# A change to a kernel

A Trainium2 kernel in raw Bass. Each change is traced through the code before it is run; then its result is given, and at the end why.

## The inputs

From the reference program:

~~~python
D_MODEL = 1024
BATCH = 1
SEQ = 1024
DEPTH = 1
DEC_BATCH = 8
DEC_SEQ = 1
PAST_LEN = 512
PAGE_SIZE = 128
N_HEADS = 8
HEAD_DIM = 64
D_ATTN = N_HEADS * HEAD_DIM
D_CONV = D_MODEL - D_ATTN
N_IDX_HEADS = 8
IDX_DIM = 64
TOPK_MAX = 256
CONV_WIDTH = 31
FFN_CONV_WIDTH = 3
D_FF = 2816
N_MEM = 256
MEM_HEADS = 4
MEM_HEAD_DIM = 64
D_MEM_ATTN = MEM_HEADS * MEM_HEAD_DIM
REL_BUCKETS = 32
REL_MAX_DIST = 128
Q_BLOCK = 128
D_IN = 3 * D_ATTN + N_IDX_HEADS * IDX_DIM + IDX_DIM + N_IDX_HEADS + 2 * D_CONV
RMS_EPS = 1e-6
LN_EPS = 1e-5
NEG_INF = -1e30
kernel_name = "hymba_dsa_conformer_convffn_decode_step"
~~~

The reference program's inputs, by name, type and shape:

~~~text
x_prompt: float32 [1, 1024, 1024]
x_sample: float32 [8, 1, 1024]
mem_prompt: float32 [1, 256, 1024]
cache_k: float32 [1, 40, 128, 8, 64]
cache_v: float32 [1, 40, 128, 8, 64]
cache_idx_k: float32 [1, 40, 128, 64]
page_table: int32 [8, 4]
cache_conv: float32 [1, 8, 30, 512]
cache_ffn: float32 [1, 8, 2, 5632]
cache_mem_k: float32 [1, 8, 256, 4, 64]
cache_mem_v: float32 [1, 8, 256, 4, 64]
rel_bias: float32 [32, 8]
norm_mix: float32 [1, 1024]
w_in: float32 [1, 1024, 3144]
conv_dw: float32 [1, 31, 512]
conv_db: float32 [1, 512]
conv_ln_g: float32 [1, 512]
conv_ln_b: float32 [1, 512]
w_o: float32 [1, 1024, 1024]
norm_mem_q: float32 [1, 1024]
norm_mem_kv: float32 [1, 1024]
w_cq: float32 [1, 1024, 256]
w_ckv: float32 [1, 1024, 512]
w_co: float32 [1, 256, 1024]
norm_ffn: float32 [1, 1024]
w_up: float32 [1, 1024, 5632]
ffn_dw: float32 [1, 3, 5632]
ffn_db: float32 [1, 5632]
w_down: float32 [1, 2816, 1024]
norm_final: float32 [1024]
~~~

## The kernel

This version passes the check below. Parts that the changes do not touch are left out, as marked.

~~~python
from contextlib import ExitStack
import numpy as np
import concourse.bass as bass
from concourse import mybir
F32 = mybir.dt.float32
F32R = mybir.dt.float32r
I32 = mybir.dt.int32
ALU = mybir.AluOpType
ACT = mybir.ActivationFunctionType
AX = mybir.AxisListType
P = 128
D = 1024
KT = D // P
S = 1024
NB = S // P
DB = 8
T = S + DB
CH = T // 3
NH = 8
DH = 64
DA = NH * DH
CT = DA // P
PAST = 512
NPG = PAST // P
TOPK = 256
TOPK_S = (PAST + 1) // 4
CW = 31
HALO = CW - 1
NM = 256
MH = 4
DFF = 2816
FT = DFF // P
NG = FT // 2
REPLACED = -3.4e38
CAUSAL = -3.0e38
NEG = -1e30
TAKEN = -3.35e38
NIN = 25
RMS_EPS, LN_EPS = 1e-6, 1e-5
R8 = 8 ** -0.5
def bucket(n):
    n = max(n, 0)
    if n < 16:
        return n
    return min(16 + int(np.float32(np.log(np.float32(n) / 16) / np.log(8.0) * 16)), 31)
def constants():
    toep = np.zeros((32, 384), np.float32)
# ... lines 48 to 54 left out
    same = (np.arange(64)[:, None] // 8 == np.arange(8)[None, :]).astype(np.float32)
    return {
        "c_ident": np.eye(P, dtype=np.float32), "c_toep": toep, "c_samp": samp, "c_causal": causal,
        "c_same": same, "c_sameT": np.ascontiguousarray(same.T),
    }
class Chain:
    def __init__(self, eng, sem):
        self.eng, self.sem, self.n = eng, sem, 0
    def link(self, ins):
        ins.then_inc(self.sem, 1)
        self.n = self.n + 1
        self.eng.wait_ge(self.sem, self.n)
def order_of_w_in():
    steps = [("slot", j) for j in range(5)] + [("ki", 0)]
    idx = [("idx", b) for b in range(2, NB)]
    for m in range(4):
        steps += [("slot", 5 + m), ("ktok", m)] + idx[:2]
        idx = idx[2:]
    for m in range(4):
        steps += [("slot", 9 + m), ("vtok", m)]
    steps += [("slot", 13 + m) for m in range(4)]
    steps += [("slot", 17 + m) for m in range(8)] + [("ctok", 0)]
    return steps
def aux_before(what, i=0):
    n = 0
    for kind, j in order_of_w_in():
        if (kind, j) == (what, i):
            return n
        n += {"slot": 0, "ki": 3, "ktok": 3, "vtok": 3, "ctok": 4}.get(kind, 8 * (1 + (j > 3)))
    return n
IN_SLOTS = ([("qi", m, 1536 + m * P, P) for m in range(4)] + [("kw", 0, 2048, 72)]
            + [("k", m, 512 + m * P, P) for m in range(4)] + [("v", m, 1024 + m * P, P) for m in range(4)]
            + [("q", m, m * P, P) for m in range(4)]
            + [x for m in range(4) for x in (("ga", m, 2120 + m * P, P), ("gb", m, 2632 + m * P, P))])
SLOT_CKV, SLOT_IN = 0, 4
SLOT_O = SLOT_IN + NIN
SLOT_CQ = SLOT_O + 8
SLOT_CO = SLOT_CQ + 2
SLOT_F = SLOT_CO + 2
SLOTS = SLOT_F + 6 * NG
def ffn_slot(r):
    if r < 4:
        return "up", 0, r
    if r >= 6 * NG - 2:
        return "down", NG - 1, r - (6 * NG - 2)
    g, q = divmod(r - 4, 6)
    return ("up", g + 1, q) if q < 4 else ("down", g, q - 4)
def up_tile(g, q):
    return 2 * g + q // 2 + (q % 2) * FT
def units_of(j):
    if j < SLOT_IN:
        return 1
    if j < SLOT_CO:
        return 3
    if j < SLOT_F:
        return 12
    r = j - SLOT_F
    if r < 4:
        return 3
    return 12 if r >= 6 * NG - 2 or (r - 4) % 6 >= 4 else 3
UNITS_TO = [sum(units_of(i) for i in range(j)) for j in range(SLOTS + 1)]
FFN0 = UNITS_TO[SLOT_F]
DOWN_END = [UNITS_TO[SLOT_F + r + 1] for r in range(6 * NG) if ffn_slot(r)[0] == "down" and ffn_slot(r)[2] == 1]
RES_AT = {1: 6, 2: 6 + 24, 3: 6 + 48 + 24 * NG - 24}
IDX_EXT = {b: P * (b + 1) for b in range(2, NB)}
IDX_AT = {b: sum(IDX_EXT[i] for i in range(2, b)) for b in range(2, NB)}
IDX_UNITS = [(b, h, f, min(512, IDX_EXT[b] - 512 * f)) for b in range(2, NB) for h in range(NH)
             for f in range(-(-IDX_EXT[b] // 512))]
IDX_AUX = [aux_before("idx", b) + sum(1 for x in IDX_UNITS[:n] if x[0] == b) + 1 for n, (b, _, _, _) in enumerate(IDX_UNITS)]
AUX_IN = aux_before("end")
ITEMS = [(b, h) for b in range(NB) for h in range(NH)]
N_ITEMS, N_LATE, N_PAGES = len(ITEMS), sum(1 for b, _ in ITEMS if b >= 4), DB * NPG
def build(nc, a, o):
    ctx = ExitStack()
    base = (nc.sbuf_base + 63) // 64 * 64
    class Region:
        def __init__(self, start, size):
            self.start, self.end, self.at = start, start + size, start
        def take(self, name, shape, dt=F32):
            n = int(np.prod(shape[1:])) * 4
            t = nc.alloc_sbuf_tensor_at(name, shape, dt, offset=self.at)
            self.at += (n + 31) // 32 * 32
            assert self.at <= self.end, (name, self.at - self.start, self.end - self.start)
            return t
        def again(self, skip=0):
            return Region(self.start + skip, self.end - self.start - skip)
    XB = KT * T * 4
    rc = Region(base, 14496)
    rw = Region(rc.end, 6 * 4096)
    rh = Region(rw.end, 2 * XB)
    rx = Region(rh.end, XB)
    rz = Region(rx.end, nc.sbuf_usable_end - rx.end)
    rxz = Region(rx.start, rz.end - rx.start)
    def sem(name):
        return ctx.enter_context(nc.semaphore(name))
    ident = rc.take("ident", [P, P])
    ones = rc.take("ones", [P, P])
    causal = rc.take("causal", [P, P])
    same = rc.take("same", [64, 8])
    sameT = rc.take("sameT", [8, 64])
    ptab = rc.take("ptab", [1, DB * NPG], I32)
    vec = rc.take("vec", [P, 52])
    cw = rc.take("cw", [P, CW * CT])
# ... lines 158 to 160 left out
    s8 = rc.take("s8", [P, 8])
# ... lines 162 to 170 left out
    ps = ctx.enter_context(nc.psum_tensor("ps", [P, 8, 512], F32))
# ... lines 172 to 196 left out
    rbt = rn.take("rbt", [32, NH])
    toep = rn.take("toep", [32, 384])
# ... lines 199 to 203 left out
    sc = r.take("sc", [P, sum(IDX_EXT.values())])
    u = r.take("u", [P, CT, HALO + S])
    kw = r.take("kw", [72, T])
    ki2 = r.take("ki2", [P, T])
    us = r.take("us", [P, CT, DB, CW])
    ksm = r.take("ksm", [DB, 2, DA])
    mid = r.at - rxz.start
    ga = r.take("ga", [P, T])
    gb = [r.take(f"gb{i}", [P, CH]) for i in range(2)]
    rr = [r.take(f"rr{i}", [P, 512]) for i in range(2)]
    kit = r.again(r.at - r.start).take("kit", [P, NB, DH])
    vT1 = r.take("vT1", [P, T])
    ks = [r.take(f"ks{i}", [P, NB, P]) for i in range(2)]
    r = rxz.again(mid)
    cpt = r.take("cpt", [HALO, DA])
    cst = r.take("cst", [DB, DA])
    r = rxz.again(mid + 4 * T + 8 * CH)
    ccr = r.take("ccr", [4 * HALO, 2, DA])
    kism = rc.take("kism", [DB, DH])
    rl = rh.again(XB + 4 * T * 4)
    y = rl.take("conv_sum", [P, CT, T])
    r = rxz.again(mid)
    lq = [r.take(f"ln_sq{i}", [P, T]) for i in range(2)]
    lr = r.take("ln_rstd", [P, T])
    lh = [r.take(f"ln_h{i}", [P, T]) for i in range(2)]
# ... lines 229 to 241 left out
    KEYS = PAST + 1
# ... lines 243 to 295 left out
    x_spill = nc.dram_tensor("x_spill", [P, KT * T], F32).ap()
    toep_d = nc.dram_tensor("toep_d", [P, NH * 384], F32).ap()
# ... lines 298 to 302 left out
    w_hi, w_lo, g_done = sem("w_hi"), sem("w_lo"), sem("g_done")
# ... lines 304 to 309 left out
    m_sq, m_ss, m_var, m_rstd, m_h, m_hi, m_lo = (sem("m_" + x) for x in ("sq", "ss", "var", "rstd", "h", "hi", "lo"))
    ckv_c, mkv_t, mkv_c = sem("ckv_c"), sem("mkv_t"), sem("mkv_c")
    mem_out = sem("mem_out")
    NPAR = 19
    in_c, aux_t, aux_c, ki_dup, ki_out = sem("in_c"), sem("aux_t"), sem("aux_c"), sem("ki_dup"), sem("ki_out")
    idx_c, gb_ok, u_ok = sem("idx_c"), sem("gb_ok"), sem("u_ok")
    kv_out = [sem(f"kv_out{i}") for i in range(2)]
    ksm_out, cc_in, conv_out = sem("ksm_out"), sem("cc_in"), sem("conv_out")
    tap, y_ok, ln_s, ln_c, ln_sq, ln_ss = (sem(x) for x in ("tap", "y_ok", "ln_s", "ln_c", "ln_sq", "ln_ss"))
    ln_var, ln_rstd, ln_h, ln_act, ln_hi, ln_lo = (sem(x) for x in ("ln_var", "ln_rstd", "ln_h", "ln_act", "ln_hi", "ln_lo"))
# ... lines 320 to 323 left out
    A = a
# ... lines 325 to 338 left out
    def pair(n):
        return ps[:, 2 * (n % 2):2 * (n % 2) + 2, :].rearrange("p a n -> p (a n)")
    def late(n):
        return sum(1 for b, _ in ITEMS[:n] if b >= 4)
    def slot_source(j):
        raw = wr[j % 2]
        tile8 = raw[:, :].rearrange("p (k n) -> p k n", n=P)
        tile2 = raw[:, :].rearrange("p (k n) -> p k n", n=512)
        rows = lambda w: w[0].rearrange("(k p) n -> p k n", p=P)
        if j < SLOT_IN:
            return rows(A["w_ckv"])[:, :, j * P:(j + 1) * P], tile8
        if j < SLOT_O:
            _, _, c0, n = IN_SLOTS[j - SLOT_IN]
            return rows(A["w_in"])[:, :, c0:c0 + n], tile8[:, :, 0:n]
        if j < SLOT_CQ:
            m = j - SLOT_O
            return rows(A["w_o"])[:, :, m * P:(m + 1) * P], tile8
        if j < SLOT_CO:
            m = j - SLOT_CQ
            return rows(A["w_cq"])[:, :, m * P:(m + 1) * P], tile8
        if j >= SLOT_F:
            kind, g, q = ffn_slot(j - SLOT_F)
            if kind == "up":
                m = up_tile(g, q)
                return rows(A["w_up"])[:, :, m * P:(m + 1) * P], tile8
            down = A["w_down"][0, 2 * P * g:2 * P * (g + 1), :].rearrange("(k p) n -> p k n", p=P)
            return down[:, :, q * 512:(q + 1) * 512], tile2
        m = j - SLOT_CO
        return rows(A["w_co"])[:, :, m * 512:(m + 1) * 512], tile2
    def w8(w, j):
        return w[j % 2][:, :].rearrange("p (k n) -> p k n", n=P)
    @block.sync
    def _(sp):
        sp.dma_start(xs[:, 0:4, :], A["x_prompt"][0, 0:512, :].rearrange("(t p) d -> p t d", p=P)).then_inc(x_in, 16)
        for t, src in ((ident, "c_ident"), (causal, "c_causal"), (same, "c_same"), (sameT, "c_sameT"),
                       (rbt, "rel_bias"), (toep, "c_toep")):
            sp.dma_start(t[:, :], A[src]).then_inc(par_in, 16)
        for i, n in enumerate(("norm_mix", "norm_mem_q", "norm_mem_kv", "norm_ffn")):
            sp.dma_start(prm[8 * i:8 * i + 8, :], A[n][0].rearrange("(r c) -> r c", c=P)).then_inc(par_in, 16)
# ... lines 378 to 389 left out
        sp.dma_start(x_spill, xT[:, :, :].rearrange("p k t -> p (k t)")).then_inc(spilled, 16)
        def load(j):
            if j >= 2:
                sp.wait_ge(w_lo, j - 1)
            src, dst = slot_source(j)
            sp.dma_start(dst, src).then_inc(w_raw[j % 2], 16)
        for j in range(SLOT_O):
            load(j)
        sp.wait_ge(idx_c, len(IDX_UNITS))
        sp.dma_start(ccr[:, :, :], A["cache_conv"][0].rearrange("(g b) j c -> (b j) g c", g=2)).then_inc(cc_in, 16)
        sp.dma_start(o["conv_sample"][0, :, 0:HALO - 1, :], A["cache_conv"][0, :, 1:HALO, :]).then_inc(conv_out, 16)
        load(SLOT_O)
        load(SLOT_O + 1)
        sp.wait_ge(ln_lo, CT)
        toeplitz = bass.AP(toep_d.tensor, P - 1, [[NH * 384 - 1, P], [384, NH], [1, 2 * P]])
        sp.dma_start(bt[:, :, :], toeplitz).then_inc(bt_in, 16)
# ... lines 406 to 408 left out
        sp.wait_ge(aT_lo, NB)
        sp.dma_start(srb1[:, :], A["rel_bias"]).then_inc(srb_in, 16)
        sp.dma_start(samp[:, :], A["c_samp"]).then_inc(srb_in, 16)
        def page(i):
            return sp.value_load(ptab[0:1, i:i + 1], min_val=0, max_val=A["cache_k"].shape[1] - 1)
        for i in range(DB * NPG):
            sp.dma_start(kip[:, i, :], A["cache_idx_k"][0, bass.ds(page(i), 1)].rearrange("a p d -> p (a d)")).then_inc(kip_in, 16)
        for i in range(DB * NPG):
            if i >= 4:
                sp.wait_ge(sk_t, i - 3)
            sp.dma_start(kpg[i % 4][:, :], A["cache_k"][0, bass.ds(page(i), 1)].rearrange("a p h d -> p (a h d)")).then_inc(kp_in[i % 4], 16)
        for b in range(DB):
            if b >= 2:
                sp.wait_ge(sv_t, b - 1)
            for q in range(NPG):
                sp.dma_start(vpg[b % 2][:, q, :], A["cache_v"][0, bass.ds(page(NPG * b + q), 1)].rearrange("a p h d -> p (a h d)")).then_inc(vp_in[b % 2], 16)
        sp.wait_ge(s_lo, 1)
        sp.dma_start(xT[:, :, :].rearrange("p k t -> p (k t)"), x_spill).then_inc(x_back, 16)
# ... lines 427 to 456 left out
    def _(pool):
# ... lines 458 to 460 left out
        def split(j):
            pool.wait_ge(w_raw[j % 2], 16 * (j // 2 + 1))
            if j >= 2:
                pool.wait_ge(g_done, UNITS_TO[j - 1])
            n = IN_SLOTS[j - SLOT_IN][3] if SLOT_IN <= j < SLOT_O else P
            view = lambda w: w[j % 2][:, :].rearrange("p (k n) -> p k n", n=P)[:, :, 0:n]
            pool.tensor_scalar(view(wh), view(wr), 1.0, 0.0, ALU.mult, ALU.add).then_inc(w_hi, 1)
            pool.wait_ge(w_hi, j + 1)
            pool.tensor_tensor(view(wl), view(wr), view(wh).bitcast(F32), ALU.subtract).then_inc(w_lo, 1)
        for j in range(SLOT_IN):
            split(j)
        def gate(m):
            for c in range(3):
                n = 3 * m + c
                t0, t1 = c * CH, min((c + 1) * CH, S)
                pool.wait_ge(gb_ok, n + 1)
                mm = pool.tensor_tensor(u[:, m, HALO + t0:HALO + t1], ga[:, t0:t1], gb[n % 2][:, 0:t1 - t0], ALU.mult)
                if c == 2:
                    mm = pool.tensor_tensor(us[:, m, :, HALO], ga[:, S:T], gb[n % 2][:, S - t0:CH], ALU.mult)
                mm.then_inc(u_ok, 1)
        for js in range(NIN):
            split(SLOT_IN + js)
            if js == 17:
                pool.memset(u[:, :, 0:HALO], 0.0)
            if js >= 20 and js % 2 == 0:
                gate((js - 20) // 2)
        gate(3)
        split(SLOT_O)
        split(SLOT_O + 1)
        pool.wait_ge(bt_in, 16)
        pool.tensor_tensor(bt[:, :, P:2 * P], bt[:, :, P:2 * P], causal[:, :].unsqueeze(1).to_broadcast([P, NH, P]),
                           ALU.add).then_inc(bt_ok, 1)
        pool.wait_ge(bt_ok, 1)
        for b in range(2, NB):
# ... lines 495 to 497 left out
            pool.tensor_tensor(nb[:, :, :], bt[:, :, :], near.unsqueeze(1).to_broadcast([P, NH, 2 * P]),
                               ALU.add).then_inc(nb_ok, 1)
        pool.wait_ge(aT_lo, NB)
        pool.memset(qbd[:, :, :, :], 0.0).then_inc(qbd_z, 1)
# ... lines 502 to 522 left out
    def _(act):
# ... lines 524 to 544 left out
        def squares(i):
            for k in range(KT):
                n = KT * i + k
                if n == 0:
                    act.wait_ge(xt_c, 2 * NB + 1)
                    act.wait_ge(toep_out, 16)
                if n >= 2:
                    act.wait_ge(n_acc, n - 1)
                if i:
                    act.wait_ge(res_c, RES_AT[i] + 3 * (k + 1))
                act.activation(nsq[n % 2][:, :], xT[:, k, :], ACT.Square).then_inc(n_sq, 1)
        def norm(i):
            if i < 3:
                squares(i)
            act.wait_ge(n_var, i + 1)
            act.activation(nr[:, :], nr[:, :], ACT.Sqrt).then_inc(n_rstd, 1)
        def norm_hi(i):
            for k in range(KT):
                act.wait_ge(n_h, KT * i + k + 1)
                act.activation(hh[:, k, :], nh_[k % 2][:, :], ACT.Copy).then_inc(n_hi, 1)
# ... lines 565 to 617 left out
        def aux(n):
            act.wait_ge(aux_t, n + 1)
            return ps[:, 6 + n % 2, :]
        def tokens_out(kv, m):
            nonlocal n_aux, n_ktok
            r, buf = n_ktok % 2, ks[n_ktok % 2]
            if n_ktok >= 2:
                act.wait_ge(kv_out[r], 16 * (n_ktok // 2))
            for g in range(2):
                act.activation(buf[:, 4 * g:4 * g + 4, :], aux(n_aux).rearrange("p (t n) -> p t n", t=4),
                               ACT.Copy).then_inc(aux_c, 1)
                n_aux += 1
            act.activation(ksm[:, kv, m * P:(m + 1) * P], aux(n_aux)[0:DB, 0:P], ACT.Copy).then_inc(aux_c, 1)
            n_aux += 1
            act.wait_ge(aux_c, n_aux)
            dst = o["v_prompt" if kv else "k_prompt"][0, 0].rearrange("(t p) h d -> p t (h d)", p=P)
            act.dma_start(dst[:, :, m * P:(m + 1) * P], buf[:, :, :]).then_inc(kv_out[r], 16)
            n_ktok += 1
        for kind, i in order_of_w_in():
# ... lines 637 to 648 left out
            elif kind == "ki":
                for g in range(3):
                    src = aux(n_aux)
                    if g < 2:
                        v4 = src.rearrange("p (t n) -> p t n", t=4)
                        act.activation(kit[:, 4 * g:4 * g + 4, :], v4[:, :, 0:DH], ACT.Copy)
                        act.activation(wj[:, 4 * g:4 * g + 4, :], v4[:, :, DH:72], ACT.Copy, scale=R8).then_inc(aux_c, 1)
                    else:
                        act.activation(kism[:, :], src[0:DB, 0:DH], ACT.Copy).then_inc(aux_c, 1)
                    n_aux += 1
                act.wait_ge(aux_c, n_aux)
                act.dma_start(o["idx_k_prompt"][0, 0].rearrange("(t p) d -> p t d", p=P), kit[:, :, :]).then_inc(ki_out, 16)
                act.dma_start(o["idx_k_sample"][0, :, 0, :], kism[:, :]).then_inc(ki_out, 16)
            elif kind == "idx":
                for n, (b, h, f, w) in enumerate(IDX_UNITS):
                    if b == i:
                        if n >= 2:
                            act.wait_ge(idx_c, n - 1)
                        act.activation(rr[n % 2][:, 0:w], aux(n_aux)[:, 0:w], ACT.Relu, scale=DH ** -0.5).then_inc(aux_c, 1)
                        n_aux += 1
            elif kind == "ktok":
                tokens_out(0, i)
            elif kind == "vtok":
                tokens_out(1, i)
            else:
                act.dma_start(o["k_sample"][0, :, 0].rearrange("b h d -> b (h d)"), ksm[:, 0, :]).then_inc(ksm_out, 16)
                act.dma_start(o["v_sample"][0, :, 0].rearrange("b h d -> b (h d)"), ksm[:, 1, :]).then_inc(ksm_out, 16)
                act.activation(cpt[:, :], aux(n_aux)[0:HALO, :], ACT.Copy).then_inc(aux_c, 1)
                act.activation(cst[:, :], aux(n_aux + 1)[0:DB, :], ACT.Copy).then_inc(aux_c, 1)
                n_aux += 2
                act.wait_ge(aux_c, n_aux)
                act.dma_start(o["conv_prompt"][0, 0], cpt[:, :]).then_inc(conv_out, 16)
                act.dma_start(o["conv_sample"][0, :, HALO - 1, :], cst[:, :]).then_inc(conv_out, 16)
                for g in range(2):
                    src = aux(n_aux)
                    for m in range(CT):
                        mm = act.activation(us[:, m, 4 * g:4 * g + 4, 0:HALO],
                                            src[:, m * 120:(m + 1) * 120].rearrange("p (b j) -> p b j", b=4), ACT.Copy)
                    mm.then_inc(aux_c, 1)
                    n_aux += 1
        act.activation(kws[:, :], kw[:, S:T], ACT.Copy)
        act.wait_ge(ksm_out, 32)
        act.wait_ge(conv_out, 48)
        for r in range(2):
            act.wait_ge(kv_out[r], 64)
        for m in range(CT):
            act.wait_ge(ln_c, m + 1)
            if m >= 2:
                act.wait_ge(ln_ss, m - 1)
            act.activation(lq[m % 2][:, :], y[:, m, :], ACT.Square).then_inc(ln_sq, 1)
        act.wait_ge(ln_var, 1)
        act.activation(lr[:, :], lr[:, :], ACT.Sqrt).then_inc(ln_rstd, 1)
        for m in range(CT):
            act.wait_ge(ln_h, m + 1)
            act.activation(lh[m % 2][:, :], lh[m % 2][:, :], ACT.Silu, scale=vec[:, 44 + m:45 + m],
                           bias=vec[:, 48 + m:49 + m]).then_inc(ln_act, 1)
            act.wait_ge(ln_act, m + 1)
            act.activation(hh[:, CT + m, :], lh[m % 2][:, :], ACT.Copy).then_inc(ln_hi, 1)
        for i in range(len(ITEMS) + 8):
            if i < len(ITEMS):
# ... lines 709 to 713 left out
                act.activation(row, row, ACT.Exp, bias=mx[:, i % 4, 2:3], scale=DH ** -0.5,
                               accum_out=rs[:, b % 2, h:h + 1]).then_inc(exp_ok, 1)
            if 2 <= i < len(ITEMS) + 2:
                n = i - 2
# ... lines 718 to 844 left out
    def _(dve):
# ... lines 846 to 877 left out
        def norm_lo(n):
            k = n % KT
            dve.wait_ge(n_hi, n + 1)
            dve.tensor_tensor(hl[:, k, :], nh_[k % 2][:, :], hh[:, k, :].bitcast(F32), ALU.subtract).then_inc(n_lo, 1)
# ... lines 882 to 897 left out
        for n, (b, h, f, w) in enumerate(IDX_UNITS):
            dst = sc[:, IDX_AT[b] + 512 * f:IDX_AT[b] + 512 * f + w]
            dve.wait_ge(aux_c, IDX_AUX[n])
            if h == 0:
                dve.tensor_scalar(dst, rr[n % 2][:, 0:w], wj[:, b, 0:1], None, ALU.mult).then_inc(idx_c, 1)
            else:
                dve.wait_ge(idx_c, n + 1 - (-(-IDX_EXT[b] // 512)))
                dve.scalar_tensor_tensor(out=dst, in0=rr[n % 2][:, 0:w], scalar=wj[:, b, h:h + 1], in1=dst,
                                         op0=ALU.mult, op1=ALU.add).then_inc(idx_c, 1)
        dve.wait_ge(idx_c, len(IDX_UNITS))
        for b in range(2, NB):
            diag = sc[:, IDX_AT[b] + P * b:IDX_AT[b] + P * (b + 1)]
            mm = dve.scalar_tensor_tensor(out=diag, in0=causal[:, :], scalar=CAUSAL / NEG, in1=diag, op0=ALU.mult, op1=ALU.add)
        self_.link(mm)
        for b in range(2, NB):
            row = sc[:, IDX_AT[b]:IDX_AT[b] + IDX_EXT[b]]
            for _ in range(TOPK // 8):
                self_.link(dve.max(s8[:, :], row))
                self_.link(dve.match_replace(row, s8[:, :], row, REPLACED))
            self_.link(dve.tensor_scalar(row, row, TAKEN, NEG, ALU.is_gt, ALU.mult))
        dve.wait_ge(u_ok, 3 * CT)
        dve.wait_ge(g_done, UNITS_TO[SLOT_O])
        for m in range(CT):
            dve.tensor_scalar(y[:, m, 0:S], u[:, m, 0:S], cw[:, m:m + 1], vec[:, 40 + m:41 + m], ALU.mult, ALU.add).then_inc(tap, 1)
        with dve.Fori(1, CW) as j:
            for m in range(CT):
                dve.wait_ge(tap, CT * j + (m + 1 - CT))
                dve.scalar_tensor_tensor(out=y[:, m, 0:S], in0=u[:, m, bass.ds(j, S)],
                                         scalar=cw[:, bass.ds(CT * j + m, 1)], in1=y[:, m, 0:S],
                                         op0=ALU.mult, op1=ALU.add).then_inc(tap, 1)
        dve.wait_ge(aux_c, AUX_IN)
        taps = cw[:, :].rearrange("p (j m) -> p m j", m=CT)
        for m in range(CT):
            mm = dve.tensor_tensor(us[:, m, :, :], us[:, m, :, :], taps[:, m, :].unsqueeze(1).to_broadcast([P, DB, CW]), ALU.mult)
        self_.link(mm)
        for m in range(CT):
            mm = dve.tensor_reduce(usr[:, m, :], us[:, m, :, :], AX.X, ALU.add)
        self_.link(mm)
        for m in range(CT):
            mm = dve.tensor_scalar(y[:, m, S:T], usr[:, m, :], vec[:, 40 + m:41 + m], None, ALU.add)
        mm.then_inc(y_ok, 1)
        c3 = lambda x: x.rearrange("p (c n) -> p c n", c=3)
        dve.wait_ge(ln_s, 1)
        dve.wait_ge(y_ok, 1)
        dve.wait_ge(tap, CT * CW)
        for m in range(CT):
            dve.scalar_tensor_tensor(out=c3(y[:, m, :]), in0=ps[:, 0:3, 0:CH], scalar=-1.0 / DA, in1=c3(y[:, m, :]),
                                     op0=ALU.mult, op1=ALU.add).then_inc(ln_c, 1)
        dve.wait_ge(ln_ss, CT)
        self_.link(dve.tensor_scalar(c3(lr[:, :]), ps[:, 3:6, 0:CH], 1.0 / DA, LN_EPS, ALU.mult, ALU.add))
        dve.reciprocal(lr[:, :], lr[:, :]).then_inc(ln_var, 1)
        dve.wait_ge(ln_rstd, 1)
        def ln_low(m):
            dve.wait_ge(ln_hi, m + 1)
            dve.tensor_tensor(hl[:, CT + m, :], lh[m % 2][:, :], hh[:, CT + m, :].bitcast(F32), ALU.subtract).then_inc(ln_lo, 1)
        for m in range(CT):
            if m >= 2:
                dve.wait_ge(ln_lo, m - 1)
            dve.tensor_tensor(lh[m % 2][:, :], y[:, m, :], lr[:, :], ALU.mult).then_inc(ln_h, 1)
            if m >= 1:
                ln_low(m - 1)
        dve.wait_ge(ln_h, CT)
        ln_low(CT - 1)
        for i in range(len(ITEMS) + 9):
            if i < len(ITEMS):
# ... lines 963 to 971 left out
                if h == 0:
                    dve.wait_ge(nb_ok, b - 1) if b >= 2 else dve.wait_ge(bt_ok, 1)
                add = nb[:, h, :] if b >= 2 else bt[:, h, P * (1 - b):2 * P]
                ins = dve.tensor_tensor_reduce(out=lg[i % 2][:, k0:ext], in0=pair(i)[:, k0:ext], in1=add, scale=1.0, scalar=CAUSAL,
# ... lines 976 to 1015 left out
        for _ in range(TOPK_S // 8):
# ... lines 1017 to 1023 left out
        self_.link(dve.tensor_tensor_reduce(out=sself[:, :], in0=ps[0:64, 3, 0:8], in1=same[:, :], scale=1.0, scalar=0.0,
                                            op0=ALU.mult, op1=ALU.add, accum_out=ssm[:, 1:2]))
# ... lines 1026 to 1041 left out
        def add_to_x(m, unit, bank, count):
            for c in range(3):
                cols = slice(c * CH, (c + 1) * CH)
                dve.wait_ge(g_done, unit + c + 1)
                dve.tensor_tensor(xT[:, m, cols], xT[:, m, cols], ps[:, bank + c, 0:CH], ALU.add).then_inc(res_c, 1)
# ... lines 1047 to 1109 left out
        def down(g, half, unit0):
            for m in range(4 * half, 4 * half + 4):
                for c in range(3):
                    n = 3 * m + c
                    cols = slice(c * CH, (c + 1) * CH)
                    dve.wait_ge(g_done, unit0 + n + 1)
                    dve.wait_ge(res_c, 6 + 48 + 24 * g + n)
                    dve.tensor_tensor(xT[:, m, cols], xT[:, m, cols], ps[:, 6 + n % 2, 0:CH], ALU.add).then_inc(res_c, 1)
# ... lines 1118 to 1139 left out
    def _(pe):
        def tr(out, in_):
            n = in_.shape[0]
            q = in_.start_partition() if callable(in_.start_partition) else in_.start_partition
            return pe.transpose(out, in_, ident[q:q + n, q:q + n])
        def gemm(out, j, m0, m, ktiles, hi, lo, width=P):
            view = lambda w: w[j % 2][:, :].rearrange("p (k n) -> p k n", n=width)
            for k in range(ktiles):
                for q, (w, x) in enumerate(((wh, hi), (wh, lo), (wl, hi))):
                    mm = pe.matmul(out, view(w)[:, k, m0:m0 + m], x(k), start=(k == 0 and q == 0),
                                   stop=(k == ktiles - 1 and q == 2))
            return mm
# ... lines 1152 to 1204 left out
        def norm_sum(i):
            pe.wait_ge(n_acc, KT * (i + 1))
            for c in range(3):
                mm = pe.matmul(ps[:, c, 0:CH], ones[:, :], nr[:, c * CH:(c + 1) * CH], start=True, stop=True)
            mm.then_inc(n_ss, 1)
        norm_sum(0)
        n_aux = 0
        def aux():
            nonlocal n_aux
            if n_aux >= 2:
                pe.wait_ge(aux_c, n_aux - 1)
            n_aux += 1
            return ps[:, 6 + (n_aux - 1) % 2, :]
        def in_slot(js):
            kind, m, _, cols = IN_SLOTS[js]
            j = SLOT_IN + js
            pe.wait_ge(w_lo, j + 1)
            for c in range(3):
                if js >= 2:
                    pe.wait_ge(in_c, 3 * js + c - 5)
                out = ps[0:cols, 3 * (js % 2) + c, 0:CH]
                at = slice(c * CH, (c + 1) * CH)
                gemm(out, j, 0, cols, KT, lambda k: hh[:, k, at], lambda k: hl[:, k, at]).then_inc(g_done, 1)
        def tokens(src):
            for g in range(2):
                bank = aux()
                for q in range(4):
                    t = 4 * g + q
                    mm = tr(bank[:, q * P:q * P + src.shape[0]], src[:, t * P:(t + 1) * P])
                mm.then_inc(aux_t, 1)
            tr(aux()[0:DB, 0:src.shape[0]], src[:, S:T]).then_inc(aux_t, 1)
        pe.wait_ge(mkv_c, 4)
        pe.wait_ge(n_lo, KT)
        pe.wait_ge(n_var, 1)
        for kind, i in order_of_w_in():
            if kind == "slot":
                in_slot(i)
            elif kind == "ki":
                pe.wait_ge(in_c, 15)
                tokens(kw[:, :])
            elif kind == "idx":
# ... lines 1246 to 1253 left out
            elif kind == "ktok":
                pe.wait_ge(in_c, 3 * (5 + i) + 3)
                tokens(kT_[:, i, :])
            elif kind == "vtok":
                pe.wait_ge(in_c, 3 * (9 + i) + 3)
                tokens(vT1[:, :])
            else:
                pe.wait_ge(u_ok, 12)
# ... lines 1262 to 1272 left out
                    for m in range(CT):
                        mm = tr(bank[:, m * 120:(m + 1) * 120], ccr[:, g, m * P:(m + 1) * P])
                    mm.then_inc(aux_t, 1)
        pe.wait_ge(tap, CT * CW)
        pe.wait_ge(y_ok, 1)
        for c in range(3):
            for m in range(CT):
                mm = pe.matmul(ps[:, c, 0:CH], ones[:, :], y[:, m, c * CH:(c + 1) * CH], start=(m == 0), stop=(m == CT - 1))
        mm.then_inc(ln_s, 1)
        for m in range(CT):
            pe.wait_ge(ln_sq, m + 1)
            for c in range(3):
                mm = pe.matmul(ps[:, 3 + c, 0:CH], ones[:, :], lq[m % 2][:, c * CH:(c + 1) * CH], start=(m == 0), stop=(m == CT - 1))
            mm.then_inc(ln_ss, 1)
        pe.wait_ge(ln_var, 1)
        pe.wait_ge(aux_c, AUX_IN)
        for i in range(len(ITEMS) + 13):
            if i < len(ITEMS):
# ... lines 1291 to 1339 left out
        def combine(n):
            pe.wait_ge(si_r, n + 1)
            pe.matmul(ps[0:DB, 5, :], wsel[:, n, :], rsm[n % 2][:, 0:PAST], start=(n == 0), stop=(n == DB - 1))
            pe.matmul(ps[0:DB, 6, 0:1], wsel[:, n, :], rsm[n % 2][:, PAST:KEYS], start=(n == 0), stop=(n == DB - 1)).then_inc(si_w, 1)
# ... lines 1344 to 1494 left out
        def up(g, slot0):
            for q in range(4):
                pe.wait_ge(w_lo, slot0 + (q + 1))
                for c in range(3):
                    at = slice(c * CH, (c + 1) * CH)
                    pe.wait_ge(f_c, 12 * g + (3 * q + c + 1))
                    gemm(ps[:, 3 * (q % 2) + c, 0:CH], SLOT_F + q, 0, P, KT, lambda k: hh[:, k, at], lambda k: hl[:, k, at]).then_inc(g_done, 1)
        def down(g, slot0, e):
            pe.wait_ge(glo, 2 * g + 2)
            for n in range(24):
                m, c = divmod(n, 3)
                at = slice(c * CH, (c + 1) * CH)
                if n % 12 == 0:
                    pe.wait_ge(w_lo, slot0 + (m // 4 + 1))
                pe.wait_ge(res_c, 24 * g + (6 + 48 - 1 + n))
                gemm(ps[:, 6 + n % 2, 0:CH], SLOT_F + m // 4, m % 4 * P, P, 2, lambda k: gh[e][:, k, at], lambda k: gl[e][:, k, at], 512).then_inc(g_done, 1)
# ... lines 1511 to 1538 left out
_INS = ["x_prompt", "x_sample", "mem_prompt", "cache_k", "cache_v", "cache_idx_k", "page_table", "cache_conv",
# ... lines 1540 to 1542 left out
_OUTS = [("y_prompt", (1, S, D)), ("y_sample", (DB, 1, D)), ("k_prompt", (1, 1, S, NH, DH)),
# ... lines 1544 to 1547 left out
def kernel(**inputs):
# ... lines 1549 to 1552 left out
    for name, x in [(n, inputs[n]) for n in _INS] + sorted(constants().items()):
        x = np.ascontiguousarray(x)
        arrays[f"in_{name}"] = x
        a[name] = nc.dram_tensor(f"in_{name}", x.shape, mybir.dt.from_np(x.dtype), kind="ExternalInput").ap()
    for name, shape in _OUTS:
        o[name] = nc.dram_tensor(f"out_{name}", shape, F32, kind="ExternalOutput").ap()
# ... lines 1559 to 1562 left out
~~~

## The check

Each version is built for the chip and then run in the instruction-level simulator with its race detector on. The run must end, and the outputs must be finite and agree with the reference within bounds. A version can fail by a data race, a semaphore race, a deadlock, NaN or inf, wrong values, a read of memory that it has not written, or a refusal by the build. The simulator fills memory that was never written with NaN and refuses most reads of bytes that still belong to an earlier tile. The race detector takes semaphore waits and drains, with what follows from them, as order. Queue order serves between TensorE's matmuls and transposes, except in the row-tile case below; on another engine it does not order a compute instruction's write after an earlier compute instruction's read, whatever the distance. It also counts as data races, when nothing orders them, two engines on one PSUM bank and 32-partition quadrant, reads included; two matmuls from different row tiles of one tiling mode into one bank and quadrant; and two Pool instructions in which different Q7 cores both read or both write the same 16 partitions, the cores being counted from each operand's start partition. A wait on an engine's compute instruction covers its earlier compute instructions. Most reads of SBUF or PSUM bytes last written under another tensor's name are refused, padding included.

## Change 1, to the kernel above

~~~diff
--- before.py
+++ after.py
@@ -5,6 +5,8 @@
 F32 = mybir.dt.float32
 F32R = mybir.dt.float32r
 I32 = mybir.dt.int32
+U8 = mybir.dt.uint8
+BF16 = mybir.dt.bfloat16
 ALU = mybir.AluOpType
 ACT = mybir.ActivationFunctionType
 AX = mybir.AxisListType
@@ -55,7 +57,7 @@
     same = (np.arange(64)[:, None] // 8 == np.arange(8)[None, :]).astype(np.float32)
     return {
         "c_ident": np.eye(P, dtype=np.float32), "c_toep": toep, "c_samp": samp, "c_causal": causal,
-        "c_same": same, "c_sameT": np.ascontiguousarray(same.T),
+        "c_bits": np.tile(2 ** np.arange(30, -1, -1, dtype=np.int32), (P, 1)), "c_same": same, "c_sameT": np.ascontiguousarray(same.T),
     }
 class Chain:
     def __init__(self, eng, sem):
@@ -70,10 +72,10 @@
     for m in range(4):
         steps += [("slot", 5 + m), ("ktok", m)] + idx[:2]
         idx = idx[2:]
+    steps += [("slot", 9 + m) for m in range(8)]
     for m in range(4):
-        steps += [("slot", 9 + m), ("vtok", m)]
-    steps += [("slot", 13 + m) for m in range(4)]
-    steps += [("slot", 17 + m) for m in range(8)] + [("ctok", 0)]
+        steps += [("slot", 17 + m), ("vtok", m)] + ([("ctok", 0)] if m == 1 else [])
+    steps += [("slot", 21 + m) for m in range(4)]
     return steps
 def aux_before(what, i=0):
     n = 0
@@ -83,9 +85,9 @@
         n += {"slot": 0, "ki": 3, "ktok": 3, "vtok": 3, "ctok": 4}.get(kind, 8 * (1 + (j > 3)))
     return n
 IN_SLOTS = ([("qi", m, 1536 + m * P, P) for m in range(4)] + [("kw", 0, 2048, 72)]
-            + [("k", m, 512 + m * P, P) for m in range(4)] + [("v", m, 1024 + m * P, P) for m in range(4)]
-            + [("q", m, m * P, P) for m in range(4)]
-            + [x for m in range(4) for x in (("ga", m, 2120 + m * P, P), ("gb", m, 2632 + m * P, P))])
+            + [("k", m, 512 + m * P, P) for m in range(4)]
+            + [x for m in range(4) for x in (("ga", m, 2120 + m * P, P), ("gb", m, 2632 + m * P, P))]
+            + [("v", m, 1024 + m * P, P) for m in range(4)] + [("q", m, m * P, P) for m in range(4)])
 SLOT_CKV, SLOT_IN = 0, 4
 SLOT_O = SLOT_IN + NIN
 SLOT_CQ = SLOT_O + 8
@@ -122,6 +124,8 @@
              for f in range(-(-IDX_EXT[b] // 512))]
 IDX_AUX = [aux_before("idx", b) + sum(1 for x in IDX_UNITS[:n] if x[0] == b) + 1 for n, (b, _, _, _) in enumerate(IDX_UNITS)]
 AUX_IN = aux_before("end")
+AUX_CONV = aux_before("ctok") + 4
+BIG = range(2, NB)
 ITEMS = [(b, h) for b in range(NB) for h in range(NH)]
 N_ITEMS, N_LATE, N_PAGES = len(ITEMS), sum(1 for b, _ in ITEMS if b >= 4), DB * NPG
 def build(nc, a, o):
@@ -131,7 +135,7 @@
         def __init__(self, start, size):
             self.start, self.end, self.at = start, start + size, start
         def take(self, name, shape, dt=F32):
-            n = int(np.prod(shape[1:])) * 4
+            n = int(np.prod(shape[1:])) * (1 if dt == U8 else 2 if dt == BF16 else 4)
             t = nc.alloc_sbuf_tensor_at(name, shape, dt, offset=self.at)
             self.at += (n + 31) // 32 * 32
             assert self.at <= self.end, (name, self.at - self.start, self.end - self.start)
@@ -139,7 +143,7 @@
         def again(self, skip=0):
             return Region(self.start + skip, self.end - self.start - skip)
     XB = KT * T * 4
-    rc = Region(base, 14496)
+    rc = Region(base, 14464)
     rw = Region(rc.end, 6 * 4096)
     rh = Region(rw.end, 2 * XB)
     rx = Region(rh.end, XB)
@@ -204,6 +208,7 @@
     sc = r.take("sc", [P, sum(IDX_EXT.values())])
     u = r.take("u", [P, CT, HALO + S])
     kw = r.take("kw", [72, T])
+    ki2_at = r.at - rxz.start
     ki2 = r.take("ki2", [P, T])
     us = r.take("us", [P, CT, DB, CW])
     ksm = r.take("ksm", [DB, 2, DA])
@@ -211,7 +216,9 @@
     ga = r.take("ga", [P, T])
     gb = [r.take(f"gb{i}", [P, CH]) for i in range(2)]
     rr = [r.take(f"rr{i}", [P, 512]) for i in range(2)]
-    kit = r.again(r.at - r.start).take("kit", [P, NB, DH])
+    r4 = r.again(r.at - r.start)
+    kit = r4.take("kit", [P, NB, DH])
+    kism = r4.take("kism", [DB, DH])
     vT1 = r.take("vT1", [P, T])
     ks = [r.take(f"ks{i}", [P, NB, P]) for i in range(2)]
     r = rxz.again(mid)
@@ -219,9 +226,23 @@
     cst = r.take("cst", [DB, DA])
     r = rxz.again(mid + 4 * T + 8 * CH)
     ccr = r.take("ccr", [4 * HALO, 2, DA])
-    kism = rc.take("kism", [DB, DH])
-    rl = rh.again(XB + 4 * T * 4)
-    y = rl.take("conv_sum", [P, CT, T])
+    r = rxz.again(ki2_at)
+    hits = r.take("hits", [P, 3840], U8)
+    HIT_AT = {7: 0, 6: 1024, 5: 1920, 4: 2688, 3: 3328, 2: 0}
+    th = r.take("th", [P, 6])
+    cand = r.take("th_cand", [P, 6])
+    cnt = r.take("th_count", [P, 6])
+    keep = r.take("th_keep", [P, 6])
+    sign = r.take("th_sign", [P, 6])
+    less = r.take("th_less", [P, 6])
+    bits = rc.take("th_bits", [P, 31], I32)
+    r = rxz.again(mid)
+    rank = r.take("tie_rank", [P, S])
+    tie = r.take("tie", [P, S], BF16)
+    over = r.take("over", [P, S], BF16)
+    y = u
+    r = rxz.again(mid)
+    yt = [r.take(f"conv_sum{i}", [P, S]) for i in range(2)]
     r = rxz.again(mid)
     lq = [r.take(f"ln_sq{i}", [P, T]) for i in range(2)]
     lr = r.take("ln_rstd", [P, T])
@@ -310,7 +331,8 @@
     m_sq, m_ss, m_var, m_rstd, m_h, m_hi, m_lo = (sem("m_" + x) for x in ("sq", "ss", "var", "rstd", "h", "hi", "lo"))
     ckv_c, mkv_t, mkv_c = sem("ckv_c"), sem("mkv_t"), sem("mkv_c")
     mem_out = sem("mem_out")
-    NPAR = 19
+    NPAR = 20
+    th_cand, th_cnt, th_keep, th_set = sem("th_cand_ok"), sem("th_counted"), sem("th_keep_ok"), sem("th_set")
     in_c, aux_t, aux_c, ki_dup, ki_out = sem("in_c"), sem("aux_t"), sem("aux_c"), sem("ki_dup"), sem("ki_out")
     idx_c, gb_ok, u_ok = sem("idx_c"), sem("gb_ok"), sem("u_ok")
     kv_out = [sem(f"kv_out{i}") for i in range(2)]
@@ -371,7 +393,7 @@
     def _(sp):
         sp.dma_start(xs[:, 0:4, :], A["x_prompt"][0, 0:512, :].rearrange("(t p) d -> p t d", p=P)).then_inc(x_in, 16)
         for t, src in ((ident, "c_ident"), (causal, "c_causal"), (same, "c_same"), (sameT, "c_sameT"),
-                       (rbt, "rel_bias"), (toep, "c_toep")):
+                       (bits, "c_bits"), (rbt, "rel_bias"), (toep, "c_toep")):
             sp.dma_start(t[:, :], A[src]).then_inc(par_in, 16)
         for i, n in enumerate(("norm_mix", "norm_mem_q", "norm_mem_kv", "norm_ffn")):
             sp.dma_start(prm[8 * i:8 * i + 8, :], A[n][0].rearrange("(r c) -> r c", c=P)).then_inc(par_in, 16)
@@ -393,13 +415,13 @@
                 sp.wait_ge(w_lo, j - 1)
             src, dst = slot_source(j)
             sp.dma_start(dst, src).then_inc(w_raw[j % 2], 16)
-        for j in range(SLOT_O):
+        for j in range(SLOT_IN + 17):
             load(j)
         sp.wait_ge(idx_c, len(IDX_UNITS))
         sp.dma_start(ccr[:, :, :], A["cache_conv"][0].rearrange("(g b) j c -> (b j) g c", g=2)).then_inc(cc_in, 16)
         sp.dma_start(o["conv_sample"][0, :, 0:HALO - 1, :], A["cache_conv"][0, :, 1:HALO, :]).then_inc(conv_out, 16)
-        load(SLOT_O)
-        load(SLOT_O + 1)
+        for j in range(SLOT_IN + 17, SLOT_O + 2):
+            load(j)
         sp.wait_ge(ln_lo, CT)
         toeplitz = bass.AP(toep_d.tensor, P - 1, [[NH * 384 - 1, P], [384, NH], [1, 2 * P]])
         sp.dma_start(bt[:, :, :], toeplitz).then_inc(bt_in, 16)
@@ -480,11 +502,10 @@
                 mm.then_inc(u_ok, 1)
         for js in range(NIN):
             split(SLOT_IN + js)
-            if js == 17:
+            if js == 9:
                 pool.memset(u[:, :, 0:HALO], 0.0)
-            if js >= 20 and js % 2 == 0:
-                gate((js - 20) // 2)
-        gate(3)
+            if 12 <= js <= 18 and js % 2 == 0:
+                gate((js - 12) // 2)
         split(SLOT_O)
         split(SLOT_O + 1)
         pool.wait_ge(bt_in, 16)
@@ -695,7 +716,7 @@
             act.wait_ge(ln_c, m + 1)
             if m >= 2:
                 act.wait_ge(ln_ss, m - 1)
-            act.activation(lq[m % 2][:, :], y[:, m, :], ACT.Square).then_inc(ln_sq, 1)
+            act.activation(lq[m % 2][:, :], y[:, m, 0:T], ACT.Square).then_inc(ln_sq, 1)
         act.wait_ge(ln_var, 1)
         act.activation(lr[:, :], lr[:, :], ACT.Sqrt).then_inc(ln_rstd, 1)
         for m in range(CT):
@@ -909,23 +930,81 @@
             diag = sc[:, IDX_AT[b] + P * b:IDX_AT[b] + P * (b + 1)]
             mm = dve.scalar_tensor_tensor(out=diag, in0=causal[:, :], scalar=CAUSAL / NEG, in1=diag, op0=ALU.mult, op1=ALU.add)
         self_.link(mm)
-        for b in range(2, NB):
-            row = sc[:, IDX_AT[b]:IDX_AT[b] + IDX_EXT[b]]
-            for _ in range(TOPK // 8):
-                self_.link(dve.max(s8[:, :], row))
-                self_.link(dve.match_replace(row, s8[:, :], row, REPLACED))
-            self_.link(dve.tensor_scalar(row, row, TAKEN, NEG, ALU.is_gt, ALU.mult))
+        row = lambda b: sc[:, IDX_AT[b]:IDX_AT[b] + IDX_EXT[b]]
+        hit = lambda b: hits[:, HIT_AT[b]:HIT_AT[b] + IDX_EXT[b]]
+        col = lambda x, b: x[:, b - 2:b - 1]
+        for n, b in enumerate(BIG[::-1]):
+            if b == 2:
+                dve.wait_ge(th_cnt, 1)
+            dve.tensor_scalar(hit(b), row(b), 0.0, float(-TOPK), ALU.is_ge, ALU.add, accum_out=col(cnt, b)).then_inc(th_cnt, 1)
+        dve.tensor_scalar(th[:, :], ident[:, 0:6], 0.0, None, ALU.mult).then_inc(th_set, 2)
+        dve.wait_ge(th_cnt, 6)
+        self_.link(dve.tensor_scalar(keep[:, :], cnt[:, :], 0.0, None, ALU.is_ge))
+        for b in BIG:
+            ext = IDX_EXT[b]
+            dve.tensor_scalar(col(less, b), col(keep, b), float(ext - 2 * TOPK + 1), float(TOPK - 1 - ext), ALU.mult, ALU.add)
+        self_.link(dve.tensor_scalar(sign[:, :], keep[:, :], 2.0, -1.0, ALU.mult, ALU.add))
+        for b in BIG:
+            ins = dve.tensor_scalar(row(b), row(b), col(sign, b), None, ALU.mult)
+        self_.link(ins)
+        groups = ((7, 6), (5, 4, 3, 2))
+        part = lambda x, g: x[:, 4:6] if g == 0 else x[:, 0:4]
+        with dve.Fori(0, 31) as i:
+            for g in range(2):
+                dve.wait_ge(th_set, 2 * i + (g + 1))
+                dve.tensor_scalar(part(cand, g).bitcast(I32), part(th, g).bitcast(I32), bits[:, bass.ds(i, 1)], None,
+                                  ALU.bitwise_or).then_inc(th_cand, 1)
+            for g in range(2):
+                dve.wait_ge(th_cand, 2 * i + (g + 1))
+                for b in groups[g]:
+                    if b == 2:
+                        dve.wait_ge(th_cnt, 6 * i + 7)
+                    dve.tensor_scalar(hit(b), row(b), col(cand, b), col(less, b), ALU.is_ge, ALU.add,
+                                      accum_out=col(cnt, b)).then_inc(th_cnt, 1)
+            for g in range(2):
+                dve.wait_ge(th_cnt, 6 * i + (6 + (2, 6)[g]))
+                dve.scalar_tensor_tensor(out=part(keep, g), in0=part(cnt, g), scalar=0.0, in1=part(cand, g),
+                                         op0=ALU.is_ge, op1=ALU.mult).then_inc(th_keep, 1)
+            for g in range(2):
+                dve.wait_ge(th_keep, 2 * i + (g + 1))
+                dve.tensor_tensor(part(th, g), part(th, g), part(keep, g), ALU.max).then_inc(th_set, 1)
+        dve.wait_ge(th_set, 64)
+        self_.link(dve.tensor_tensor(th[:, :], th[:, :], sign[:, :], ALU.mult))
+        for b in BIG:
+            ins = dve.tensor_scalar(row(b), row(b), col(sign, b), None, ALU.mult)
+        self_.link(ins)
         dve.wait_ge(u_ok, 3 * CT)
-        dve.wait_ge(g_done, UNITS_TO[SLOT_O])
-        for m in range(CT):
-            dve.tensor_scalar(y[:, m, 0:S], u[:, m, 0:S], cw[:, m:m + 1], vec[:, 40 + m:41 + m], ALU.mult, ALU.add).then_inc(tap, 1)
-        with dve.Fori(1, CW) as j:
-            for m in range(CT):
-                dve.wait_ge(tap, CT * j + (m + 1 - CT))
-                dve.scalar_tensor_tensor(out=y[:, m, 0:S], in0=u[:, m, bass.ds(j, S)],
-                                         scalar=cw[:, bass.ds(CT * j + m, 1)], in1=y[:, m, 0:S],
+        dve.wait_ge(aux_c, AUX_CONV)
+        for b in BIG:
+            n = IDX_EXT[b]
+            dve.tensor_scalar(tie[:, 0:n], row(b), col(th, b), None, ALU.is_equal)
+            self_.link(dve.tensor_scalar(over[:, 0:n], row(b), col(th, b), float(-TOPK), ALU.is_gt, ALU.add, accum_out=col(cnt, b)))
+            dve.tensor_scalar(col(keep, b), col(cnt, b), -1.0, None, ALU.mult)
+            self_.link(dve.tensor_tensor_scan(rank[:, 0:n], ones[:, 0:1].to_broadcast([P, n]), tie[:, 0:n], 0.0, ALU.mult, ALU.add))
+            self_.link(dve.scalar_tensor_tensor(out=rank[:, 0:n], in0=rank[:, 0:n], scalar=col(keep, b), in1=tie[:, 0:n],
+                                                op0=ALU.is_le, op1=ALU.mult))
+            self_.link(dve.scalar_tensor_tensor(out=row(b), in0=rank[:, 0:n], scalar=-1.0, in1=over[:, 0:n],
+                                                op0=ALU.add, op1=ALU.add))
+            self_.link(dve.tensor_scalar(row(b), row(b), -NEG, None, ALU.mult))
+        for pr in range(2):
+            for e in range(2):
+                m = 2 * pr + e
+                if pr:
+                    dve.wait_ge(tap, 2 * CW - 1 + e)
+                dve.tensor_scalar(yt[e][:, :], u[:, m, HALO:HALO + S], cw[:, CT * HALO + m:CT * HALO + m + 1],
+                                  vec[:, 40 + m:41 + m], ALU.mult, ALU.add).then_inc(tap, 1)
+            with dve.Fori(0, CW - 2) as j:
+                for e in range(2):
+                    m = 2 * pr + e
+                    dve.wait_ge(tap, 2 * j + (2 * CW * pr + e + 1))
+                    dve.scalar_tensor_tensor(out=yt[e][:, :], in0=u[:, m, bass.ds(HALO - 1 - j, S)],
+                                             scalar=cw[:, bass.ds(CT * (HALO - 1) + m - CT * j, 1)], in1=yt[e][:, :],
+                                             op0=ALU.mult, op1=ALU.add).then_inc(tap, 1)
+            for e in range(2):
+                m = 2 * pr + e
+                dve.wait_ge(tap, 2 * CW * pr + 2 * (CW - 1) - 1 + e)
+                dve.scalar_tensor_tensor(out=y[:, m, 0:S], in0=u[:, m, 0:S], scalar=cw[:, m:m + 1], in1=yt[e][:, :],
                                          op0=ALU.mult, op1=ALU.add).then_inc(tap, 1)
-        dve.wait_ge(aux_c, AUX_IN)
         taps = cw[:, :].rearrange("p (j m) -> p m j", m=CT)
         for m in range(CT):
             mm = dve.tensor_tensor(us[:, m, :, :], us[:, m, :, :], taps[:, m, :].unsqueeze(1).to_broadcast([P, DB, CW]), ALU.mult)
@@ -933,6 +1012,7 @@
         for m in range(CT):
             mm = dve.tensor_reduce(usr[:, m, :], us[:, m, :, :], AX.X, ALU.add)
         self_.link(mm)
+        dve.wait_ge(tap, CT * CW)
         for m in range(CT):
             mm = dve.tensor_scalar(y[:, m, S:T], usr[:, m, :], vec[:, 40 + m:41 + m], None, ALU.add)
         mm.then_inc(y_ok, 1)
@@ -941,7 +1021,7 @@
         dve.wait_ge(y_ok, 1)
         dve.wait_ge(tap, CT * CW)
         for m in range(CT):
-            dve.scalar_tensor_tensor(out=c3(y[:, m, :]), in0=ps[:, 0:3, 0:CH], scalar=-1.0 / DA, in1=c3(y[:, m, :]),
+            dve.scalar_tensor_tensor(out=c3(y[:, m, 0:T]), in0=ps[:, 0:3, 0:CH], scalar=-1.0 / DA, in1=c3(y[:, m, 0:T]),
                                      op0=ALU.mult, op1=ALU.add).then_inc(ln_c, 1)
         dve.wait_ge(ln_ss, CT)
         self_.link(dve.tensor_scalar(c3(lr[:, :]), ps[:, 3:6, 0:CH], 1.0 / DA, LN_EPS, ALU.mult, ALU.add))
@@ -953,7 +1033,7 @@
         for m in range(CT):
             if m >= 2:
                 dve.wait_ge(ln_lo, m - 1)
-            dve.tensor_tensor(lh[m % 2][:, :], y[:, m, :], lr[:, :], ALU.mult).then_inc(ln_h, 1)
+            dve.tensor_tensor(lh[m % 2][:, :], y[:, m, 0:T], lr[:, :], ALU.mult).then_inc(ln_h, 1)
             if m >= 1:
                 ln_low(m - 1)
         dve.wait_ge(ln_h, CT)
@@ -1255,7 +1335,7 @@
                 pe.wait_ge(in_c, 3 * (5 + i) + 3)
                 tokens(kT_[:, i, :])
             elif kind == "vtok":
-                pe.wait_ge(in_c, 3 * (9 + i) + 3)
+                pe.wait_ge(in_c, 3 * (17 + i) + 3)
                 tokens(vT1[:, :])
             else:
                 pe.wait_ge(u_ok, 12)
~~~

### Trace

1. Hunks in order.
 - `U8` and `BF16`; a `c_bits` table of 2^30 down to 2^0 per partition.
 - `order_of_w_in`: slots 9 to 16, then slots 17 to 20 each with a `vtok`, with `ctok` after m == 1, then slots 21 to 24. `IN_SLOTS` moves ga/gb to 9–16, v to 17–20, q to 21–24.
 - `AUX_CONV`, `BIG`; `take` sizes by dtype; `rc` shrinks from 14496 to 14464.
 - `kism` moves behind `kit`; `hits`, `th`, `cand`, `cnt`, `keep`, `sign`, `less` go over `ki2`; `rank`, `tie`, `over`, then `yt`, go at `mid`; `y = u`.
 - `NPAR` 20; semaphores `th_cand`, `th_cnt`, `th_keep`, `th_set`.
 - Sync: `bits` load; the `cache_conv` load moves before slot 17.
 - Pool: halo memset at js 9, gates at js 12, 14, 16, 18.
 - ACT: `y[:, m, 0:T]`.
 - DVE: bitwise threshold search in place of `max`/`match_replace`; tie ranking; convolution in place in `u`.
 - PE: `vtok` waits `3 * (17 + i) + 3`.

2. `rc` space. `kism` took 64*4 = 256 bytes per partition and leaves; `bits` takes 124, padded to 128. The net is −128, while the region shrinks by 32. If 14496 held the old total, 14464 holds the new one. `NPAR` 19 to 20 matches the one added load. Closed.

3. Does the new order deadlock? Sync loads up to j = 20, then waits `idx_c` for all units. The idx steps precede slot 9, so they need no later load. Slots 17 and 18 come next, then `ctok`. Pool at js = 18 has split j = 22, which waits `g_done >= UNITS_TO[21]`, meaning slots through js 16 are done. Then `gate(3)` waits for gb slot 16, which PE has already run. PE slots 17 and 18 need w_lo of j = 21 and 22, both issued before `gate(3)`. At `ctok`, `pe.wait_ge(u_ok, 12)` is met by the four gates. No cycle appears in the printed lines.

4. Search loop semaphores. `th_set` starts at 2 from the memset-like multiply. At i = 0 the waits are 1 and 2; at i = 15, 31 and 32; at i = 30, 61 and 62; the end is 2 + 62 = 64, as waited. `th_cnt` starts at 6; at i = 0 the g = 0 wait is 8 (two counts), the g = 1 wait is 12. `hits` for b = 2 overlays b = 7 at offset 0, and `th_cnt >= 6*i + 7` covers b = 7's write, which is the first count in the trip. `cand` is rewritten only after `th_set` of the former trip, whose chain has waited for the counts and for `th_keep`. Closed.

5. `hits` and its companions over `ki2`: 3840 + 6*32 = 4032 bytes, below 4128. The DVE has waited for every `idx_c`, which follows every PE read of `ki2` through the scores. Each of the small tiles is written before it is read. Closed.

6. In-place convolution. The taps run from HALO downwards into `yt`, and the last tap writes `y[:, m, 0:S]` while reading `u[:, m, 0:S]` at equal addresses. The other readers of `u` are the `ctok` transposes, covered by `AUX_CONV`. First `tap` of pr = 0 gives 1 and 2; j = 0 waits 1 and 2; the last j = 28 waits 57 and 58; the closing taps wait 59 and 60 = 2*30 − 1 + e. For pr = 1, e = 0 waits 61. The `S:T` columns are written after `tap` 124. Closed.

7. What else does `ctok` do on ACT, now that it runs early? Its branch opens with
`act.dma_start(o["k_sample"]..., ksm[:, 0, :])` and `act.dma_start(o["v_sample"]..., ksm[:, 1, :])`.
The writers of `ksm[:, 1, :]` are `tokens_out(1, m)`, through `ksm[:, kv, m * P:(m + 1) * P]`. Before, `vtok` 0 to 3 all preceded `ctok`. Now ACT walks slot 17, vtok 0, slot 18, vtok 1, ctok, slot 19, vtok 2, slot 20, vtok 3. At the DMA's issue, columns 0:256 of `ksm[:, 1]` are written and columns 256:512 are not. The K half is complete, since all `ktok` steps came earlier.

8. Could the DMA run late enough to see them? Nothing delays it: it is issued before ACT even copies `cpt`, and vtok 2 needs the remaining `ctok` transposes, slot 19's gemms and its drain into `vT1`. So the DMA reads bytes that no instruction has yet written under the name `ksm`. These bytes either hold the NaN fill or were last written under an earlier tensor of the shared region (which one lies in left-out lines); the check refuses such reads. No second v_sample transfer appears in this printed branch. This is a finding, certain in program order.

9. The same spot gives a second fault: vtok 2's ACT write to `ksm[0:8, 1, 256:384]` follows the in-flight DMA read with no `ksm_out` wait between; `act.wait_ge(ksm_out, 32)` comes only after the whole loop. That is a write-after-read race, met later than the read.

10. `rank` at `mid`, 4096 bytes, covers `cpt` (mid to mid+2048) and `cst` (to mid+4096). Those are sources of the `conv_prompt` and `conv_sample` DMAs. Before writing `rank`, the DVE waits `u_ok` and `aux_c >= AUX_CONV`. The last `aux_c` increments of `ctok` come from ACT copies issued after the DMAs, but these are engine completions. The Trainium skill's DMA page says that only the full completion semaphore shows a transfer is done, and `conv_out` is waited by ACT alone, after the loop. So `tensor_tensor_scan` into `rank[:, 0:384]` is unordered with the read of `cpt`. A further race, later than step 8.

11. `tie` and `over` lie at mid+4096 to mid+8192, over `ga`'s tail, `gb`, and part of `rr` and of `ccr` (both mid+6880 on). `ga` and `gb` are done by `u_ok` 12, `rr` by the full `idx_c`, and `ccr` is read by PE transposes covered by `AUX_CONV`. `yt` ends at mid+8192, below `vT1` at mid+10976. Closed. Whether ACT's `vT1` write waits for both `ki_out` transfers sits in left-out lines.

12. Weighing. The earliest and certain fault is the v_sample DMA reading half of `ksm[:, 1]` before `vtok` 2 and 3 write it. The `ksm` rewrite race and the `rank` against `cpt` race follow; a detector naming those first would make it a data race, and a silent NaN copy would show as NaN in `v_sample`. The forecast is a refused read of unwritten bytes.

Verdict before the run: it reads memory that it has not written, or goes out of bounds (chance of passing: 3 in 100).

### Result

The version read memory that it had not written, or went out of bounds.

~~~text
RuntimeError: Attempt to read data for sbuf tensor ksm_103 (id: 60) accessed memory that's potentially conflicting with
  - cfr_91 (line 139, 
~~~

## Trying a fix

Step 8 holds: `ksm_103` still carries `cfr_91` bytes under part of columns 256:512 of `ksm[:, 1, :]`; the message is cut after line 139. The `v_sample` transfer must follow `vtok` 3. Step 10's `conv_out` slip and PE's missing `in_c` wait for the last q slot are mended too.

~~~diff
--- before.py
+++ after.py
@@ -694,5 +694,4 @@
             else:
                 act.dma_start(o["k_sample"][0, :, 0].rearrange("b h d -> b (h d)"), ksm[:, 0, :]).then_inc(ksm_out, 16)
-                act.dma_start(o["v_sample"][0, :, 0].rearrange("b h d -> b (h d)"), ksm[:, 1, :]).then_inc(ksm_out, 16)
                 act.activation(cpt[:, :], aux(n_aux)[0:HALO, :], ACT.Copy).then_inc(aux_c, 1)
                 act.activation(cst[:, :], aux(n_aux + 1)[0:DB, :], ACT.Copy).then_inc(aux_c, 1)
@@ -708,4 +707,5 @@
                     mm.then_inc(aux_c, 1)
                     n_aux += 1
+        act.dma_start(o["v_sample"][0, :, 0].rearrange("b h d -> b (h d)"), ksm[:, 1, :]).then_inc(ksm_out, 16)
         act.activation(kws[:, :], kw[:, S:T], ACT.Copy)
         act.wait_ge(ksm_out, 32)
@@ -976,4 +976,5 @@
         dve.wait_ge(u_ok, 3 * CT)
         dve.wait_ge(aux_c, AUX_CONV)
+        dve.wait_ge(conv_out, 48)
         for b in BIG:
             n = IDX_EXT[b]
@@ -1354,4 +1355,5 @@
                         mm = tr(bank[:, m * 120:(m + 1) * 120], ccr[:, g, m * P:(m + 1) * P])
                     mm.then_inc(aux_t, 1)
+        pe.wait_ge(in_c, 3 * NIN)
         pe.wait_ge(tap, CT * CW)
         pe.wait_ge(y_ok, 1)
~~~

`tokens_out(1, 3)` waits for its `aux_c` copies, so the moved DMA reads a full row, and `ksm_out` still reaches 32. Three transfers bring `conv_out` to 48 without needing anything that the DVE does after its new wait. `in_c` should end at 3 * 25 = 75, three per slot, and keeps the layer-norm sums out of banks 0 to 2 until slot 24 is drained. The drains, and the waits before `vT1` is written over `kit` and `kism`, lie in left-out lines and remain the risk. Chance of passing: 72 in 100.

The patched version passed the check.

The run confirms that the refused read is gone once the `v_sample` transfer follows `vtok` 3; the patched version was not run on a chip. The patch cures the fault and gives up the early issue. No run tested the other two waits alone. `dve.wait_ge(conv_out, 48)` covers the transfer that reads `cpt` and the one that reads `cst`, which `rank` also overwrites; it waits as well for the transfer from `cache_conv` to `conv_sample`, which reads neither. "PE's missing `in_c` wait" guessed at left-out drains. Directly after `vtok` 3 would also serve.

## Why change 1 failed

The check's rule that most reads of bytes last written under another tensor's name are refused, here that of a DMA's source, decides the case. Before the change the step order, with ACT's own waits, protected the line: all four `vtok` steps preceded `ctok`, and each `tokens_out` has `act.wait_ge(aux_c, n_aux)` before its own transfer. A chip would be harmed by the code itself: v_sample would receive leftover bytes for its upper half (not run).

The trace in hindsight. Step 7 decided it, and step 8 carried it to the refused read. The message speaks to step 8's open choice: at least some of the bytes are older ones, `cfr`'s.

The race of step 9 is gone from the patched version because the `v_sample` transfer comes after all `ksm` writes; `k_sample` stays in the branch, and its half is not written again. The race of step 10 is closed there by `dve.wait_ge(conv_out, 48)`. No run showed either race by itself.

The trace did not look at a possible PSUM hazard: the last slot, js 24, fills banks 0 to 2, and the `ones` matmuls into `ps[:, c, 0:CH]` have no printed wait for its drain. The patched version adds `pe.wait_ge(in_c, 3 * NIN)`; left-out lines leave the earlier state open.

Steps 5 and 6 leaned on left-out lines for PE reads, and step 11 for the waits before ACT's `vT1` write.

To carry over. When a step list is reordered, check every transfer inside a moved step for reads of a buffer that other steps fill piece by piece, and confirm that all the pieces still come first.
